# A change to a kernel

A Trainium2 kernel in raw Bass. Each change is traced through the code before it is run; then its result is given, and at the end why.

## The inputs

From the reference program:

~~~python
D_MODEL = 1024
BATCH = 1
SEQ = 512
DEPTH = 1
DEC_BATCH = 8
DEC_SEQ = 4
PAST_LEN = 2048
PAGE_SIZE = 128
HEAD_DIM = 64
POOL_WINDOWS = (2, 4, 8, 16)
POOL_GROUP = D_MODEL // 16
POOL_WIDTH = POOL_GROUP * len(POOL_WINDOWS)
POOL_BUF = max(POOL_WINDOWS) - 1
NSA_HEADS = D_MODEL // 128
NSA_KV_HEADS = 2
NSA_HPG = NSA_HEADS // NSA_KV_HEADS
NSA_WIDTH = NSA_HEADS * HEAD_DIM
KV_WIDTH = 2 * NSA_KV_HEADS * HEAD_DIM
CMP_BLOCK = 32
CMP_STRIDE = 16
SLC_BLOCK = 64
SLC_TOPK = 16
WINDOW = 512
SEL_Q_BLOCK = 32
WIN_Q_BLOCK = 128
MEM_TOKENS = 256
MEM_HEADS = 4
MEM_WIDTH = MEM_HEADS * HEAD_DIM
NUM_BUCKETS = 32
MAX_DISTANCE = 128
N_EXPERTS = 32
TOP_K = 4
D_FF = D_MODEL
SWIGLU_ALPHA = 1.702
SWIGLU_LIMIT = 7.0
MOE_BLOCK = 64
N_BRANCH = 3
EPS = 1e-6
IN_SPLITS = (POOL_WIDTH, NSA_WIDTH, MEM_WIDTH, KV_WIDTH, KV_WIDTH, KV_WIDTH, 3 * NSA_HEADS, N_BRANCH * D_MODEL)
D_IN = sum(IN_SPLITS)
SCALE = HEAD_DIM ** -0.5
kernel_name = "hybrid_pool_nsa_memxattn_moe_step"
~~~

The reference program's inputs, by name, type and shape:

~~~text
x_prompt: float32 [1, 512, 1024]
x_sample: float32 [8, 4, 1024]
cache_cmp_kv: float32 [1, 160, 128, 2, 2, 64]
cache_slc_kv: float32 [1, 160, 128, 2, 2, 64]
cache_win_kv: float32 [1, 8, 512, 2, 2, 64]
cache_mem_kv: float32 [1, 8, 256, 2, 4, 64]
state_pool: float32 [1, 8, 15, 256]
page_table: int32 [8, 16]
mem_prompt: float32 [1, 256, 1024]
rel_bias: float32 [32, 8]
norm1_g: float32 [1, 1024]
w_in: float32 [1, 1024, 4888]
nsa_qk_norm: float32 [1, 4, 64]
mem_qk_norm: float32 [1, 2, 64]
cmp_w: float32 [1, 2, 32, 64, 64]
cmp_pe: float32 [1, 2, 32, 64]
pool_w: float32 [1, 4, 64, 64]
pool_scale: float32 [1, 256]
mem_norm_g: float32 [1, 1024]
w_mem_kv: float32 [1, 1024, 512]
w_up_pool: float32 [1, 256, 1024]
w_up_nsa: float32 [1, 512, 1024]
w_up_mem: float32 [1, 256, 1024]
w_out: float32 [1, 1024, 1024]
norm2_g: float32 [1, 1024]
router_w: float32 [1, 1024, 32]
router_b: float32 [1, 32]
w_gu: float32 [1, 32, 1024, 2048]
b_gu: float32 [1, 32, 2048]
w_down: float32 [1, 32, 1024, 1024]
b_down: float32 [1, 32, 1024]
~~~

## The kernel

This version passes the check below. Parts that the changes do not touch are left out, as marked.

~~~python
import math
from contextlib import ExitStack
import numpy as np
import concourse.bass as bass
from concourse import mybir
F32 = mybir.dt.float32
BF16 = mybir.dt.bfloat16
I32 = mybir.dt.int32
U32 = mybir.dt.uint32
ALU = mybir.AluOpType
ACT = mybir.ActivationFunctionType
AX = mybir.AxisListType.X
D = 1024
# ... lines 14 to 17 left out
NT = 5
ROWS = [128, 128, 128, 128, 32]
KD = D // 128
# ... lines 21 to 38 left out
QSCALE = HD ** -0.5
HALF = NTOK // 2
TOPK = 4
SLOTS = 96
GROUPS_E = SLOTS // 32
# ... lines 44 to 51 left out
ALPHA = 1.702
LIMIT = 7.0
def shape_constants():
# ... lines 55 to 116 left out
    spread = np.zeros((SLOTS, GROUPS_E, 128), np.float32)
    for g in range(GROUPS_E):
# ... lines 119 to 180 left out
def build_program(nc, i, o, stop_after=99):
    ctx = ExitStack()
    with ctx:
        of_phase = []
        def sem(name):
            of_phase.append(nc.alloc_semaphore(name=name))
            return of_phase[-1]
# ... lines 188 to 196 left out
        psum = ctx.enter_context(nc.psum_tensor("psum", [128, 8, 512], F32))
        cursor = [0]
        def take(*dims, dt=F32):
            n = int(np.prod(dims))
            words = n if dt in (F32, I32, U32) else -(-n // 2)
            at = arena[:, cursor[0]:cursor[0] + words]
            cursor[0] += words + words % 2
            assert cursor[0] <= 53000, cursor[0]
            if dt != F32:
                at = at.bitcast(dt)[:, 0:n]
            if len(dims) == 1:
                return at
            names = "abcd"[:len(dims)]
            return at.rearrange(f"p ({' '.join(names)}) -> p {' '.join(names)}",
                                **{n_: d_ for n_, d_ in zip(names, dims)})
        def bank(b, n=1):
            return psum[:, b] if n == 1 else psum[:, b:b + n]
# ... lines 214 to 369 left out
        with nc.Block() as block:
# ... lines 371 to 440 left out
            def _(act):
# ... lines 442 to 444 left out
                for n in range(7):
# ... lines 446 to 448 left out
                    act.activation(root[0:r, n:n + 1], sumsq[0:r, n:n + 1], ACT.Sqrt, bias=eps[0:r],
                                   scale=1.0 / D).then_inc(s_root, 1)
                def evacuate(n):
# ... lines 452 to 456 left out
                    for c, (a, b) in enumerate(CH):
                        act.wait_ge(s_zp, 4 * n + c + 1)
                        act.activation(zt[0:r, n % 2, a:b], bank(2 + c)[0:r, 0:b - a], ACT.Copy).then_inc(s_ze, 1)
                def evacuate_mem(m):
                    act.wait_ge(s_zp, 21 + m)
                    act.activation(zm[:, m], bank(2 + m), ACT.Copy).then_inc(s_ze, 1)
                def roots(n):
                    r = rows_of(n)
                    act.wait_ge(s_ss, n + 1)
                    act.activation(rt16[0:r], ss16[0:r], ACT.Sqrt, bias=eps[0:r], scale=1.0 / HD).then_inc(s_rt, 1)
                def heads_out(n):
# ... lines 468 to 470 left out
                    act.activation(qT[:, :, t], bank(6)[:, 0:4 * r].rearrange("p (a b) -> p a b", a=4), ACT.Copy,
                                   scale=QSCALE).then_inc(s_te, 1)
                    act.wait_ge(s_tq, 2 * n + 2)
                    b7 = bank(7)[:, 0:4 * r].rearrange("p (a b) -> p a b", a=4)
                    act.activation(qmT[:, :, t], b7[:, 0:2], ACT.Copy, scale=QSCALE).then_inc(s_te, 1)
                    act.activation(ksT[:, t], b7[:, 2], ACT.Copy).then_inc(s_te, 1)
                    act.activation(kwT[:, t], b7[:, 3], ACT.Copy).then_inc(s_te, 1)
                def keys_out(m):
                    act.wait_ge(s_tq, 11 + m)
                    act.activation(kmT[:, :, 128 * m:128 * m + 128],
                                   bank(7)[:, 0:256].rearrange("p (a b) -> p a b", a=2), ACT.Copy).then_inc(s_te, 1)
                for n in range(NT):
# ... lines 483 to 485 left out
                    act.activation(gates[0:ROWS[n], n], zt[0:ROWS[n], n % 2, 1536:WTOK], ACT.Sigmoid).then_inc(s_gn, 1)
# ... lines 487 to 494 left out
                def table_out(h):
                    act.wait_ge(s_tb, h + 1)
                    act.activation(table[h], table_psum(h), ACT.Copy).then_inc(s_ta, 1)
                act.wait_ge(s_uz, 1)
                for k in range(2):
                    act.wait_ge(s_up, 2 * k + 1)
                    act.activation(u_prompt[:, k, 16:16 + HALF], bank(2 + 2 * k)[:, 0:HALF], ACT.Copy).then_inc(s_ue, 1)
                    if k == 0:
                        act.wait_ge(s_bc, 1)
                        act.activation(bias_cmp_p.rearrange("p h m -> p m h"),
                                       bank(0)[:, 0:8 * SHIFTS].rearrange("p (m h) -> p m h", h=8), ACT.Copy).then_inc(s_bce, 1)
                    act.wait_ge(s_up, 2 * k + 2)
                    b = bank(3 + 2 * k)
                    act.activation(u_prompt[:, k, 16 + HALF:], b[:, 0:NP_TOK - HALF], ACT.Copy).then_inc(s_ue, 1)
                    act.activation(u_sample[:, k, :, 16:], b[:, NP_TOK - HALF:HALF].rearrange("p (s t) -> p s t", t=TS),
                                   ACT.Copy).then_inc(s_ue, 1)
                    act.activation(u_new[:, k], b[:, NP_TOK - HALF:HALF], ACT.Copy).then_inc(s_ue, 1)
                    for h in (1, 3, 4) if k == 0 else (5, 6, 7):
                        table_out(h)
                for k in range(2):
                    act.wait_ge(s_ht, k + 1)
                    act.activation(u_sample[:, k, :, 1:16], bank(6 + k)[:, 0:120].rearrange("p (s t) -> p s t", t=15),
                                   ACT.Copy).then_inc(s_he, 1)
                act.wait_ge(s_ht, 3)
                act.activation(u_rows[0:15, 0], bank(0)[0:15, 0:256], ACT.Copy).then_inc(s_he, 1)
                act.wait_ge(s_ht, 4)
                act.activation(u_rows[0:32, 1], bank(1)[0:32, 0:256], ACT.Copy).then_inc(s_he, 1)
                for h in range(2):
                    for k in range(2):
                        act.wait_ge(s_pp, 2 * h + k + 1)
                        act.activation(oT_pool[:, k, h * HALF:(h + 1) * HALF], bank(2 + 2 * k + h)[:, 0:HALF], ACT.Copy,
                                       scale=psc[:, k:k + 1]).then_inc(s_po, 1)
            @block.vector
            def _(dve):
# ... lines 529 to 533 left out
                def norm(n):
# ... lines 535 to 539 left out
                    dve.tensor_scalar(xn[0:r, n % 2], src(n), rinv[0:r, n:n + 1], None, ALU.mult).then_inc(s_xn, 1)
                def to_hT(n):
                    r = rows_of(n)
                    g = g1c if n < NT else gmc
                    for h in range(2):
                        dve.wait_ge(s_tp, 2 * n + h + 1)
                        dve.tensor_tensor(dstT(n)[:, 4 * h:4 * h + 4], bank(h)[:, 0:4 * r].rearrange("p (a b) -> p a b", a=4),
                                          g[:, 4 * h:4 * h + 4].unsqueeze(2).to_broadcast([128, 4, r]),
                                          ALU.mult).then_inc(s_hT, 1)
                def head_norm(n):
# ... lines 550 to 559 left out
                    link(dve.tensor_tensor(zh, zh, ri16[0:r, 0:heads].unsqueeze(2).to_broadcast([r, heads, HD]), ALU.mult))
                    dve.tensor_tensor(z, z, g, ALU.mult).then_inc(s_zn, 1)
# ... lines 562 to 578 left out
                dve.tensor_scalar(row_index, pages, float(PAGE // SUB), cols[:, 1:2], ALU.mult,
# ... lines 580 to 588 left out
                for k in range(2):
# ... lines 590 to 597 left out
                    link(dve.tensor_tensor(a[:, 16:W], a[:, 16:W], inv_count[:, k], ALU.mult))
                    dve.tensor_tensor(dT[:, k, 0:NP_TOK], a[:, 16:W], u[:, 16:W], ALU.subtract).then_inc(s_dT, 1)
                dve.wait_ge(s_he, 2)
                for k in range(2):
# ... lines 602 to 610 left out
                    for h in range(2):
                        q = slice(64 * h, 64 * h + 64)
                        link(dve.tensor_scalar(z_[q, :, 16:WS], y_[q, :, 16:WS], 1.0 / (2, 4, 8, 16)[2 * k + h], None, ALU.mult))
# ... lines 614 to 616 left out
            def _(pool):
                pool.wait_ge(s_rel, 48)
                bf16_parts(linked(pool, s_rp, [0]), pool, rel_parts, rel_rest, rel_part)
                for n in range(NT + 2):
# ... lines 621 to 625 left out
                    if n < NT:
                        pool.wait_ge(s_ze, 4 * n + 2)
                        z = zt[0:r, n % 2, 0:D]
                        pool.tensor_tensor(zsq[0:r], z, z, ALU.mult).then_inc(s_sq, 1)
# ... lines 630 to 632 left out
                    else:
                        pool.wait_ge(s_ze, 16 + n)
                        z = zm[:, n - NT, 0:256]
                        pool.tensor_tensor(zsq[:, 0:256], z, z, ALU.mult).then_inc(s_sq, 1)
# ... lines 637 to 842 left out
        with nc.Block() as block:
# ... lines 844 to 888 left out
            def _(act):
                act.wait_ge(s_pb, 1)
                for r in range(2):
                    q = slice(64 * r, 64 * r + 64)
                    act.activation(pe_bias[q, :], bank(7)[q, 0:4].rearrange("p (c r) -> p r c", r=2)[:, r],
                                   ACT.Copy).then_inc(s_pbe, 1)
                act.wait_ge(s_pbe, 2)
                cp = lambda a, b: act.activation(a, b, ACT.Copy)
                def after(s):
# ... lines 898 to 902 left out
                    act.activation(v_cmp[0:n, s], bank(6)[0:n, 128:256], ACT.Copy).then_inc(s_vcm, 1)
                    act.wait_ge(s_ksum, s + 1)
                    act.activation(kc_rt[0:n], kc_ss[0:n], ACT.Sqrt, bias=eps[0:n], scale=1.0 / HD).then_inc(s_kr, 1)
                    act.wait_ge(s_kt, s + 1)
                    act.activation(kcT[:, s, 0:n], bank(7)[:, 0:n], ACT.Copy).then_inc(s_kc, 1)
# ... lines 908 to 925 left out
            def _(dve):
# ... lines 927 to 930 left out
                def after(s):
# ... lines 932 to 939 left out
                    link(dve.tensor_tensor(heads(kn[0:n]), heads(bank(6)[0:n, 0:128]),
                                           kc_ri[0:n].unsqueeze(2).to_broadcast([n, 2, HD]), ALU.mult))
                    dve.tensor_tensor(kn[0:n], kn[0:n], gain_kc[0:n], ALU.mult).then_inc(s_kn, 1)
# ... lines 943 to 1025 left out
        C, M, S, W_ = range(4)
# ... lines 1027 to 1055 left out
        with nc.Block() as block:
# ... lines 1057 to 1088 left out
            def _(act):
                copy = lambda a, b: act.activation(a, b, ACT.Copy)
# ... lines 1091 to 1094 left out
                def exponentials(kind, r, out, in_, at_max, at_sum, scale=-1.0):
                    return act.activation(out, in_, ACT.Exp, bias=stats[:, r, at_max:at_max + 1], scale=scale,
# ... lines 1097 to 1116 left out
                def heads_out(r):
                    filled(act, 6, "o", r)
                    for g in range(2):
                        q = slice(64 * g, 64 * g + 64)
                        rows = bank(6)[q, 0:128].rearrange("d (s p g t) -> d g p s t", s=4, p=4, g=2)[:, g]
                        ins = act.activation(oT_nsa[q, :, NP_TOK + 16 * r:NP_TOK + 16 * r + 16].rearrange("d p (s t) -> d p s t", s=4),
                                             rows, ACT.Copy)
                    ins.then_inc(free[6], 1)
                def memory_out(r):
                    b = bank_of("om", r)
                    filled(act, b, "om", r)
                    for mp in range(2):
                        for m2 in range(2):
                            q = slice(64 * m2, 64 * m2 + 64)
                            rows = bank(b)[q, 128 * mp:128 * mp + 128].rearrange("d (s m t) -> d m s t", s=4, t=4)
                            ins = act.activation(oT_mem[q, mp, NP_TOK + 16 * r:NP_TOK + 16 * r + 16].rearrange("d (s t) -> d s t", s=4),
                                                 rows[:, 2 * mp + m2], ACT.Copy)
# ... lines 1134 to 1154 left out
            def _(dve):
# ... lines 1156 to 1194 left out
                def compressed(r):
                    dve.wait_ge(d_ex, exp_no(C, r))
                    link(dve.reciprocal(stats[:, r, 2:3], stats[:, r, 1:2]))
                    dve.tensor_scalar(p_cmp[:, r, 0:NCMP_S], p_cmp[:, r, 0:NCMP_S], stats[:, r, 2:3], None, ALU.mult).then_inc(d_pn, 1)
# ... lines 1199 to 1207 left out
                def choose(r):
# ... lines 1209 to 1217 left out
                    dve.tensor_scalar(k[:, 3], k[:, 3], NEG, None, ALU.mult).then_inc(d_pk, 1)
                def first_rows(r):
                    filled(dve, 2 + r, "cv", r)
                    dve.tensor_scalar(o_rows[:, r], bank(2 + r)[:, 0:128], gate_rows[:, r, 0:1], None, ALU.mult).then_inc(free[2 + r], 1)
# ... lines 1222 to 1228 left out
                def memory_rows(r):
# ... lines 1230 to 1232 left out
                    dve.tensor_scalar(om_rows[:, r], bank(b)[:, 0:256], stats[:, r, 5:6], None, ALU.mult).then_inc(free[b], 1)
# ... lines 1234 to 1261 left out
                def selected_rows(r):
                    dve.wait_ge(d_ex, exp_no(S, r))
                    link(dve.reciprocal(stats[:, r, 13:14], stats[:, r, 12:13]))
                    link(dve.tensor_tensor(stats[:, r, 13:14], gate_rows[:, r, 1:2], stats[:, r, 13:14], ALU.mult))
                    filled(dve, 2 + r, "sv", r)
                    emptied(dve, 3 - r, "wv", r)
                    dve.scalar_tensor_tensor(o_rows[:, r], bank(2 + r)[:, 0:128], stats[:, r, 13:14], o_rows[:, r], ALU.mult,
                                             ALU.add).then_inc(free[2 + r], 1)
                def window_rows(r):
# ... lines 1271 to 1273 left out
                    link(dve.tensor_tensor(stats[:, r, 20:21], gate_rows[:, r, 2:3], stats[:, r, 20:21], ALU.mult))
                    filled(dve, 3 - r, "wv", r)
                    emptied(dve, 2 + r, "cv", r)
                    dve.scalar_tensor_tensor(o_rows[:, r], bank(3 - r)[:, 0:128], stats[:, r, 20:21], o_rows[:, r], ALU.mult,
# ... lines 1278 to 1327 left out
            def _(pe):
# ... lines 1329 to 1338 left out
                def small(r):
                    b = 2 + r
                    to_fill(pe, b, "small", r)
                    for s, rows in enumerate(rows_of_seq):
                        pe.matmul(bank(b)[rows, 0:NCMP_S], q_rows[:, 4 * r + s], kcT[:, 4 * r + s, 0:NCMP_S],
                                  start=True, stop=True, tile_position=(0, 32 * s))
# ... lines 1345 to 1367 left out
                def score(n):
# ... lines 1369 to 1373 left out
                    if kind == M:
                        for mp in range(2):
                            for s, rows in enumerate(rows_of_seq):
                                mm = pe.matmul(bank(b)[rows, 0:MEM], qm_rows[:, mp, 4 * r + s], kT(n, s)[:, 256 * mp:256 * mp + 256],
                                               start=(mp == 0), stop=(mp == 1), tile_position=(0, 32 * s))
                    else:
                        for s, rows in enumerate(rows_of_seq):
                            mm = pe.matmul(bank(b)[rows], q_rows[:, 4 * r + s], kT(n, s), start=True, stop=True,
                                           tile_position=(0, 32 * s))
# ... lines 1383 to 1387 left out
                def compressed_rows(r):
                    emptied(pe, 4 + r, "c", r)
                    to_fill(pe, 2 + r, "cv", r)
                    for s, rows in enumerate(rows_of_seq):
                        mm = pe.matmul(bank(2 + r)[rows, 0:128], pT_c[0:NCMP_S, r, rows], v_cmp[0:NCMP_S, 4 * r + s],
                                       start=True, stop=True, tile_position=(0, 32 * s))
# ... lines 1394 to 1404 left out
                def memory_rows(r):
# ... lines 1406 to 1408 left out
                    for a in range(2):
                        for s, rows in enumerate(rows_of_seq):
                            mm = pe.matmul(bank(b)[rows, 0:256], pT_m[:, a, rows], mem_rows[:, s, 512 * a + 256:512 * a + 512],
                                           start=(a == 0), stop=(a == 1), tile_position=(0, 32 * s))
# ... lines 1413 to 1423 left out
                def selected_rows(r):
                    to_fill(pe, 2 + r, "sv", r)
                    for a in range(SUB + 1):
# ... lines 1427 to 1431 left out
                        for s, rows in enumerate(rows_of_seq):
                            lhs, v = (probT[:, a, rows], cache_at(r, s)[:, 256 * a + 128:256 * a + 256]) if a < SUB else \
                                     (probT[0:32, 16, rows], v_slc[0:32, 4])
                            mm = pe.matmul(bank(2 + r)[rows, 0:128], lhs, v, start=(a == 0), stop=(a == SUB),
                                           tile_position=(0, 32 * s))
# ... lines 1437 to 1445 left out
                def window_rows(r):
# ... lines 1447 to 1449 left out
                    for a in range(5):
                        for s, rows in enumerate(rows_of_seq):
                            lhs, v = (pT_w[:, 128 * a:128 * a + 128][:, rows], window_of(r)[:, s, 256 * a + 128:256 * a + 256]) if a < 4 else \
                                     (pT_wn[0:32, rows], v_win[0:32, 4])
                            mm = pe.matmul(bank(3 - r)[rows, 0:128], lhs, v, start=(a == 0), stop=(a == 4),
                                           tile_position=(0, 32 * s))
# ... lines 1456 to 1566 left out
        with nc.Block() as block:
# ... lines 1568 to 1580 left out
            def _(pool):
                for i_q, (n, p) in enumerate(q_steps):
# ... lines 1583 to 1585 left out
                    if kind == MEMB:
                        pool.tensor_tensor(mem_probs(n), mem_probs(n), c[:, 0:4].unsqueeze(2).to_broadcast([128, 4, MEM]),
                                           ALU.mult).then_inc(a_pr, 1)
                    elif kind == CMP:
                        pool.tensor_tensor(compact(n), compact(n), c.rearrange("q (g p) -> q g p", g=2).unsqueeze(3)
                                           .to_broadcast([128, 2, 4, NCMP_P]), ALU.mult).then_inc(a_pr, 1)
                    else:
                        w = 128 * (t + 1)
                        for g in range(2):
                            rows = probs[:, n % RING, 4 * g + p, 0:w]
                            ins = pool.tensor_scalar(rows, rows, c[:, g:g + 1], None, ALU.mult)
                        ins.then_inc(a_pr, 1)
            @block.scalar
            def _(act):
                copy = lambda a, b, **k: act.activation(a, b, ACT.Copy, **k)
# ... lines 1601 to 1616 left out
                def exponentials(i_q):
# ... lines 1618 to 1629 left out
                    else:
                        w = 128 * (t + 1)
                        for g in range(2):
                            rows = probs[:, n % RING, 4 * g + p, 0:w]
                            act.wait_ge(a_sc, 2 * i_q + g + 1)
                            act.activation(rows, rows, ACT.Exp, bias=top[:, g:g + 1], scale=-1.0,
# ... lines 1636 to 1644 left out
            def _(dve):
# ... lines 1646 to 1689 left out
                def scales(i_q):
# ... lines 1691 to 1699 left out
                    elif kind == CMP:
# ... lines 1701 to 1703 left out
                        dve.tensor_tensor(c.rearrange("q (g p) -> q g p", g=2), tot.rearrange("q (g p) -> q g p", g=2),
                                          gate[:, 0], ALU.mult).then_inc(a_rc, 1)
                    else:
                        link(dve.reciprocal(tot[:, 0:2], tot[:, 0:2]))
                        dve.tensor_tensor(c[:, 0:2], tot[:, 0:2], gate[:, 1 + kind, :, p], ALU.mult).then_inc(a_rc, 1)
# ... lines 1709 to 1718 left out
            def _(pe):
# ... lines 1720 to 1766 left out
                def values(j):
# ... lines 1768 to 1773 left out
                    if kind == MEMB:
                        for mp in range(2):
                            for a in range(2):
                                for m2 in range(2):
                                    at = 256 + 64 * (2 * mp + m2)
                                    mm = pe.matmul(out_bank(n)[64 * m2:64 * m2 + 64, 128 * mp:128 * mp + 128],
                                                   zm[:, a, at:at + 64], probT_p[:, j % 2, m2, 128 * (2 * mp + a):128 * (2 * mp + a) + 128],
                                                   start=(a == 0), stop=(a == 1), tile_position=(0, 64 * m2))
                    elif kind == CMP:
                        for g in range(2):
                            mm = pe.matmul(out_bank(n)[64 * g:64 * g + 64], v_cmp[0:NCMP_P, NS, 64 * g:64 * g + 64],
                                           probT_p[0:NCMP_P, j % 2, g], start=True, stop=False, tile_position=(0, 64 * g))
                    else:
                        v = (v_slc, v_win)[kind]
                        for g in range(2):
                            mm = pe.matmul(out_bank(n)[64 * g:64 * g + 64], v[:, a, 64 * g:64 * g + 64], probT_p[:, j % 2, g],
                                           start=False, stop=(kind == WIN and a == t), tile_position=(0, 64 * g))
# ... lines 1791 to 1801 left out
        slot_from = take(NBLK + 1, GROUPS_E, dt=U32)
        slot_row = take(NBLK + 1, GROUPS_E, dt=U32)
        slot_gate = take(NBLK + 1, GROUPS_E)
# ... lines 1805 to 1807 left out
        b_parts = take(2048, dt=BF16)
# ... lines 1809 to 1827 left out
        before = take(128)
# ... lines 1829 to 1849 left out
        spread = take(GROUPS_E, 128)
# ... lines 1851 to 1870 left out
        xg = take(GROUPS_E, 256)
# ... lines 1872 to 1903 left out
        with nc.Block() as block:
            @block.sync
            def _(sp):
                sp.dma_start(w_up, i["w_up"].rearrange("(k p) n -> p k n", p=128)).then_inc(g_wu, 16)
                for u in range(6, 24):
# ... lines 1909 to 1911 left out
                    if u == 6:
                        sp.dma_start(w_out, i["w_out"].rearrange("(k p) n -> p k n", p=128)).then_inc(g_wo, 16)
                        for dst, src in ((router_w, i["router_w"].rearrange("(k p) n -> p k n", p=128)),
# ... lines 1915 to 1917 left out
                                         (spread[0:SLOTS], i["c_spread"].rearrange("p (g n) -> p g n", g=GROUPS_E))):
# ... lines 1919 to 1937 left out
            def _(pool):
                pool.wait_ge(r_bg, 48)
                bf16_parts(linked(pool, r_bp, [0]), pool, b_parts, bg, bf_r)
# ... lines 1941 to 1946 left out
                link(pool.tensor_tensor(hot_gate.rearrange("p n k e -> p (n k) e"), hot.rearrange("p n k e -> p (n k) e"),
                                        g4.rearrange("p n k -> p (n k)").unsqueeze(2).to_broadcast([128, NT * TOPK, NE]),
                                        ALU.mult))
# ... lines 1950 to 1952 left out
            def _(act):
                for u in range(24):
# ... lines 1955 to 1958 left out
                    act.activation(two(sig[:, s]), psum[:, 4 * s:4 * s + 2, 0:HALF], ACT.Sigmoid).then_inc(g_sg, 1)
                for n in range(NT):
# ... lines 1961 to 1966 left out
                    act.activation(root[0:r, n:n + 1], sumsq[0:r, n:n + 1], ACT.Sqrt, bias=eps[0:r], scale=1.0 / D
# ... lines 1968 to 1970 left out
                for n, (cols_n, b) in enumerate(((512, 2), (NTOK - 512, 3))):
                    act.wait_ge(r_gmt, n + 1)
                    act.activation(gmT[0:32, 512 * n:512 * n + cols_n], bank(b)[0:32, 0:cols_n], ACT.Copy).then_inc(r_gme, 1)
            @block.vector
            def _(dve):
                link = linked(dve, s_d5, [0])
                for u in range(24):
# ... lines 1978 to 1982 left out
                    dve.tensor_tensor(two(dst), psum[:, 4 * s + 2:4 * s + 4, 0:HALF], two(sig[:, s]), ALU.mult).then_inc(g_pr, 1)
# ... lines 1984 to 1995 left out
                def norm2(n):
# ... lines 1997 to 2004 left out
                    dve.scalar_tensor_tensor(x2n[0:r, n % 2], x[0:r, n], rinv[0:r, n:n + 1], g2_row[0:r], ALU.mult, ALU.mult
# ... lines 2006 to 2049 left out
                link(dve.tensor_tensor(g4, eg, eg_sum.unsqueeze(2).to_broadcast([128, NT, TOPK]), ALU.mult))
# ... lines 2051 to 2055 left out
                link(dve.tensor_tensor_scan(ends, ones[:, 0:NE], nblk, 0.0, ALU.mult, ALU.add))
                link(dve.tensor_tensor(base_, ends, nblk, ALU.subtract))
                link(dve.tensor_scalar(base_, base_, 1024.0, None, ALU.mult))
# ... lines 2059 to 2066 left out
                for n in range(NT):
                    ins = dve.tensor_tensor(hot_any[:, n], hot[:, n], comb[:, n].unsqueeze(1).to_broadcast([128, TOPK, NE]),
                                            ALU.mult)
# ... lines 2070 to 2080 left out
                link(dve.scalar_tensor_tensor(flat(slot_f), flat(over_f), -float(SLOTS), flat(slot_f), ALU.mult, ALU.add))
                for n in range(NT):
# ... lines 2083 to 2090 left out
                    link(dve.tensor_tensor(hot_blk[0:r, s, :, 0], hot_blk[0:r, s, :, 1], wide(token1[0:r, n], NBLK + 1), ALU.mult))
                    dve.tensor_tensor(hot_blk[0:r, s, :, 1], hot_blk[0:r, s, :, 1], wide(g4[0:r, n], NBLK + 1), ALU.mult
# ... lines 2093 to 2099 left out
                link(dve.tensor_scalar(is_pad[0:SLOTS], slots, 0.0, FAR + 1.0, ALU.is_equal, ALU.mult))
# ... lines 2101 to 2103 left out
                wide_rows = bank(0)[:, 0:GROUPS_E * 2 * (NBLK + 1)].rearrange("p (g v b) -> p v b g", g=GROUPS_E, v=2)
                dve.tensor_copy(slot_gate, wide_rows[:, 1])
                link(dve.tensor_scalar(slot_row, wide_rows[:, 0], 4.0, cols[:, 4:5], ALU.mult, ALU.add))
                dve.tensor_scalar(slot_from, slot_row, 4095, None, ALU.bitwise_and)
            @block.tensor
            def _(pe):
# ... lines 2110 to 2136 left out
                        for k in range(KD):
                            mm = pe.matmul(bank(2 * (n % 2) + h)[0:r], mixT[:, k, 128 * n:128 * n + r],
                                           w_out[:, k, 512 * h:512 * h + 512], start=(k == 0), stop=(k == KD - 1))
                        mm.then_inc(x_p, 1)
                def router(n):
                    r, s = ROWS[n], n % 2
                    pe.wait_ge(x_n, n + 1)
                    for h in range(2):
                        if n:
                            pe.wait_ge(x_te, 2 * n - 1 + h)
                        for k in range(4):
                            mm = pe.transpose(bank(4 + h)[:, k * r:(k + 1) * r], x2n[0:r, s, (4 * h + k) * 128:(4 * h + k + 1) * 128],
                                              ident[0:r, 0:r])
                        mm.then_inc(x_tp, 1)
                def logits(n):
                    r, s = ROWS[n], n % 2
                    pe.wait_ge(x_te, 2 * n + 2)
                    if n:
                        pe.wait_ge(x_le, n)
                    for k in range(KD):
                        mm = pe.matmul(bank(6)[0:r, 0:NE], hT2[:, s, k, 0:r], router_w[:, k], start=(k == 0),
                                       stop=(k == KD - 1))
                    mm.then_inc(x_lg, 1)
                mix_out(0)
                mix_out(1)
                for n in range(NT):
                    if n + 2 < NT:
                        mix_out(n + 2)
                    router(n)
                    logits(n)
                pe.wait_ge(r_mk, 1)
                pe.wait_ge(x_a, 2 * NT)
                for n in range(NT):
                    mm = pe.matmul(bank(4)[:, 0:NE], ones_b[0:ROWS[n]], mask[0:ROWS[n], n], start=(n == 0), stop=(n == NT - 1))
                mm.then_inc(r_cnt, 1)
                for n in range(NT):
                    for m in range(n + 1):
                        w = before_b[0:ROWS[m]] if m == n else ones_b
                        mm = pe.matmul(bank(5)[:, 32 * n:32 * n + 32], w, mask[0:ROWS[m], m], start=(m == 0), stop=(m == n))
                mm.then_inc(r_rank, 1)
                pe.wait_ge(r_eb, 1)
                pe.matmul(bank(6)[:, 64:65 + NBLK], ebw[0:NBLK + 1], ident[0:NBLK + 1, 0:NBLK + 1], start=True, stop=True
                          ).then_inc(r_ebp, 1)
                pe.wait_ge(r_gm, 3)
                for n in range(NT):
                    r = ROWS[n]
                    out = bank(2)[0:32, 128 * n:128 * n + r] if n < 4 else bank(3)[0:32, 0:r]
                    mm = pe.transpose(out, gmat[0:r, n], ident[0:r, 0:r])
                    if n >= 3:
                        mm.then_inc(r_gmt, 1)
                for n in range(NT):
                    r = ROWS[n]
                    pe.wait_ge(r_hs, n + 1)
                    for k in range(TOPK):
                        mm = pe.matmul(bank(7)[0:SLOTS, 128:130 + 2 * NBLK], hot_slot[0:r, n % 2, k],
                                       hot_blk[0:r, n % 2, k].rearrange("p v b -> p (v b)"),
                                       start=(n == k == 0), stop=(n == NT - 1 and k == TOPK - 1))
                    mm.then_inc(r_hu, 1)
                pe.wait_ge(r_sp, 1)
                for g in range(GROUPS_E):
                    mm = pe.matmul(bank(0)[:, 2 * (NBLK + 1) * g:2 * (NBLK + 1) * (g + 1)], spread[0:SLOTS, g],
                                   slot_pair[0:SLOTS].rearrange("p v b -> p (v b)"), start=True, stop=True)
                mm.then_inc(r_sq, 1)
        phase_over()
        cursor[0] = tail_base + 2 * KD * D + KD * NTOK + GROUPS_E * 256
# ... lines 2202 to 2209 stand in the diff
        cur_gate = take(4)
        assert cursor[0] <= routing_base
        G = GROUPS_E
        e_ix = sem("e_ix")
# ... lines 2214 to 2219 stand in the diff
        e_sg = sem("e_sg")
        e_d = sem("e_d")
        e_a = sem("e_a")
        e_aT = sem("e_aT")
        e_y = sem("e_y")
        e_ir = sem("e_ir")
        e_yc = sem("e_yc")
        e_out = [sem(f"e_out{g}") for g in range(G)]
        e_sent = sem("e_sent")
        p_bd, p_be = sem("p_bd"), sem("p_be")
        p_x = sem("p_x")
        y_x = sem("y_x")
        y_lo = [sem(f"y_lo{n}") for n in range(NT)]
        y_hi = [sem(f"y_hi{n}") for n in range(NT)]
        y_pair = sem("y_pair")
        y_add = sem("y_add")
        y_done = sem("y_done")
        p_out = sem("p_out")
        USES = PER_BLOCK - 2
        PE_ONLY = (mybir.EngineType.PE,)
        ORDER = [NT - 1] + list(range(NT - 1))
        GU_K = RING_W // 2048
        DN_K = RING_W // D
        gu_w = lambda slot: ring[slot].rearrange("p (k h n) -> p k h n", k=GU_K, h=2)
        dn_w = lambda slot: ring[slot].rearrange("p (k n) -> p k n", k=DN_K)
        four = lambda n: arena[:, ring_at[n]:ring_at[n] + 4096].rearrange("p (k n) -> p k n", k=TOPK)
        x_end = lambda n: arena[:, ring_at[5 + n // 4] + D * (n % 4):ring_at[5 + n // 4] + D * (n % 4) + D]
        out_p = o["y_prompt"][0]
        out_s = o["y_sample"].rearrange("s t d -> (s t) d")
        slot_of = lambda u, t: (PER_BLOCK * u + t) % WRING
        turn_of = lambda u, t: (PER_BLOCK * u + t) // WRING
        def used(eng):
            return eng.value_load(n_used[0:1, 0:1], min_val=1, max_val=NBLK)
        h_quarters = scr_h.rearrange("t (j n) -> (t j) n", j=4)
        y_quarters = y_of.rearrange("k t (j n) -> (k t j) n", j=4)
        def gu_bank(g):
            return bank(g)
        def dn_half(g):
            return bank(3 + g)[:, 0:256]
        with nc.Block() as block:
            @block.sync
            def _(sp):
                blocks = used(sp)
                sp.wait_ge(e_sent, 1)
                with sp.Fori(0, NBLK // UNROLL) as i3:
                    for u in range(UNROLL):
                        with sp.If(UNROLL * i3 + (u + 1) < blocks):
                            e = sp.value_load(e_row[0:1, bass.ds(UNROLL * i3 + (u + 1), 1)], min_val=0, max_val=NE - 1)
                            for t in range(PER_BLOCK):
                                slot = slot_of(u + 1, t)
                                was, last = divmod(PER_BLOCK * (u + 1) + t - WRING, PER_BLOCK)
                                if last == GU_PARTS - 1:
                                    sp.wait_ge(e_gu, UNROLL * G * i3 + (G * (was + 1) + G))
                                elif last == PER_BLOCK - 1:
                                    sp.wait_ge(e_y, UNROLL * G * i3 + (G * (was + 1) + G))
                                else:
                                    sp.wait_ge(e_use, UNROLL * USES * i3 + (USES * (was + 1) + last + 1 - (last >= GU_PARTS)))
                                if u == 0 and slot * RING_W // 4096 == 8:
                                    sp.wait_ge(p_x, 16 * NT)
                                sp.dma_start(ring[slot], weights(bass.ds(e, 1), t)).then_inc(e_in[slot], 16)
                            sp.nop()
                        with sp.Else():
                            sp.nop()
                sp.wait_ge(e_y, blocks * G + G)
                for n in ORDER:
                    sp.dma_start(x_end(n)[0:ROWS[n]], scr_x[128 * n:128 * n + ROWS[n]]).then_inc(y_x, 16)
                for g in range(G):
                    sp.wait_ge(e_out[g], blocks * 16)
                for n in ORDER:
                    r = ROWS[n]
                    sp.dma_start(four(n)[0:r, 0:2], y_of[0:2, 128 * n:128 * n + r].rearrange("k t n -> t k n")
                                 ).then_inc(y_lo[n], 16)
                    sp.dma_start(four(n)[0:r, 2:4], y_of[2:4, 128 * n:128 * n + r].rearrange("k t n -> t k n")
                                 ).then_inc(y_hi[n], 16)
                for m, n in enumerate(ORDER):
                    r = ROWS[n]
                    sp.wait_ge(y_done, m + 1)
                    sp.dma_start(out_p[128 * n:128 * n + 128] if r == 128 else out_s, x_end(n)[0:r]).then_inc(p_out, 16)
                sp.wait_ge(p_out, 16 * NT)
            @block.gpsimd
            def _(pool):
                def gather(b):
                    pool.tensor_copy(row_from[:, 0:G].unsqueeze(1), slot_from[:, bass.ds(b, 1)]).then_inc(e_ix, 1)
                    pool.wait_ge(e_ix, b + 1)
                    for g in range(G):
                        pool.sem_inc(e_sent, 1)
                        pool.indirect_dma_start(xg[:, g], None, h_quarters, bass.IndirectOffsetOnAxis(row_from[:, g:g + 1], 0),
                                                bounds_check=4 * NTOK - 1, oob_is_err=False).then_inc(e_g, 16)
                blocks = used(pool)
                gather(0)
                with pool.Fori(0, NBLK // 9) as nine:
                    with pool.If(9 * nine < blocks):
                        with pool.Fori(0, 9) as one:
                            b = 9 * nine + one
                            with pool.If(b < blocks):
                                pool.wait_ge(e_xT, b + 1)
                                gather(b + 1)
                                pool.tensor_copy(cur_gate[:, 0:G].unsqueeze(1), slot_gate[:, bass.ds(b, 1)]).then_inc(e_ir, 1)
                                pool.tensor_copy(row_to[:, 0:G].unsqueeze(1), slot_row[:, bass.ds(b, 1)]).then_inc(e_ir, 1)
                                pool.wait_ge(e_ir, 2 * b + 2)
                                for g in range(G):
                                    pool.wait_ge(e_yc, G * b + G + g + 1)
                                    pool.sem_inc(e_sent, 1)
                                    pool.indirect_dma_start(y_quarters, bass.IndirectOffsetOnAxis(row_to[:, g:g + 1], 0),
                                                            y_rows[:, g], None, bounds_check=4 * 1024 * TOPK - 1, oob_is_err=False
                                                            ).then_inc(e_out[g], 16)
                                for g in range(G):
                                    pool.wait_ge(e_out[g], 16 * b + 16)
                            with pool.Else():
                                pool.nop()
                    with pool.Else():
                        pool.nop()
                pool.wait_ge(e_g, blocks * (16 * G) + 16 * G)
                for m, n in enumerate(ORDER[:-1]):
                    r = ROWS[n]
                    pool.wait_ge(y_hi[n], 16)
                    pool.tensor_tensor(four(n)[0:r, 2], four(n)[0:r, 2], four(n)[0:r, 3], ALU.add).then_inc(y_pair, 1)
            @block.scalar
            def _(act):
                act.sem_inc(e_yc, G)
# ... lines 2340 to 2345 stand in the diff
                        with act.Fori(0, 9) as one:
                            b = 9 * nine + one
# ... lines 2348 to 2358 stand in the diff
                    with act.Else():
                        act.nop()
            @block.vector
            def _(dve):
# ... lines 2363 to 2369 stand in the diff
                    for h in range(2):
                        r = ROWS[n]
                        dve.wait_ge(p_bd, 2 * n + h + 1)
                        sl = x[0:r, n, 512 * h:512 * h + 512]
                        dve.tensor_tensor(sl, bank((2 * n + h) % 8)[0:r], sl, ALU.add).then_inc(p_be, 1)
                blocks = used(dve)
                with dve.Fori(0, NBLK // 9) as nine:
                    with dve.If(9 * nine < blocks):
# ... lines 2378 to 2393 stand in the diff
                                    dve.transpose(actT[:, g], act_h[:, g]).then_inc(e_aT, 1)
                                to_xgT(b + 1)
                                dve.nop()
                            with dve.Else():
                                dve.nop()
                    with dve.Else():
                        dve.nop()
                dve.wait_ge(y_x, 16 * NT)
                link = linked(dve, y_add, [0])
                for m, n in enumerate(ORDER):
                    r = ROWS[n]
                    dve.wait_ge(y_lo[n], 16)
                    for k in range(2):
                        link(dve.tensor_tensor(x_end(n)[0:r], x_end(n)[0:r], four(n)[0:r, k], ALU.add))
                    if m < NT - 1:
                        dve.wait_ge(y_pair, m + 1)
                    else:
                        dve.wait_ge(y_hi[n], 16)
                        link(dve.tensor_tensor(x_end(n)[0:r], x_end(n)[0:r], four(n)[0:r, 3], ALU.add))
                    dve.tensor_tensor(x_end(n)[0:r], x_end(n)[0:r], four(n)[0:r, 2], ALU.add).then_inc(y_done, 1)
            @block.tensor
            def _(pe):
                def into(g, k, slot, part):
# ... lines 2417 to 2424 stand in the diff
                    for t in range(GU_PARTS, PER_BLOCK):
                        slot = slot_of(u, t)
                        if g == 0:
                            pe.wait_ge(e_in[slot], 16 * (UNROLL * PER_BLOCK // WRING) * i3 + (16 * turn_of(u, t) + 16))
                        for part in range(DN_K):
                            k = DN_K * (t - GU_PARTS) + part
                            for j in range(4):
                                mm = pe.matmul(dn_half(g)[32 * j:32 * j + 32], actT[:, g, 32 * k:32 * k + 32],
                                               dn_w(slot)[:, part, 256 * j:256 * j + 256], start=(k == 0), stop=(k == KD - 1),
                                               tile_position=(0, 32 * j))
                        if g == G - 1 and t < PER_BLOCK - 1:
                            mm.then_inc(e_use, 1)
                    mm.then_inc(e_y, 1)
                for n in range(NT):
                    for h in range(2):
                        r = ROWS[n]
                        if n == NT - 1:
# ... lines 2442 to 2447 stand in the diff
                blocks = used(pe)
                with nc.Fori(0, NBLK // 9, engines=PE_ONLY, hint_back_edge=True) as nine:
                    with pe.If(9 * nine < blocks):
                        with nc.Fori(0, 9 // UNROLL, engines=PE_ONLY, hint_back_edge=True) as three:
                            i3 = (9 // UNROLL) * nine + three
                            for u in range(UNROLL):
# ... lines 2454 to 2467 stand in the diff
                                        for g in range(G):
                                            for part in range(GU_K):
                                                mm = into(g, GU_K * t + part, slot, part)
                                            if t == GU_PARTS - 1:
                                                mm.then_inc(e_gu, 1)
                                        if t < GU_PARTS - 1:
# ... lines 2474 to 2479 stand in the diff
                    with pe.Else():
                        pe.nop()
def kernel(**inputs):
    import concourse.bacc as bacc
    from concourse.bass_utils import run_bass_kernel_spmd
    arrays = lay_out({k: np.asarray(v) for k, v in inputs.items()})
    arrays.update(shape_constants())
    nc = bacc.Bacc("TRN2", target_bir_lowering=False, num_devices=1)
    ins = {k: nc.dram_tensor(f"in_{k}", v.shape, mybir.dt.from_np(v.dtype), kind="ExternalInput").ap()
           for k, v in arrays.items()}
    outs = {k: nc.dram_tensor(f"out_{k}", shape, F32, kind="ExternalOutput").ap() for k, shape in OUTPUTS.items()}
    build_program(nc, ins, outs)
    done = run_bass_kernel_spmd(nc, [{f"in_{k}": v for k, v in arrays.items()}], core_ids=[0])
    return tuple(done.results[0][f"out_{k}"] for k in OUTPUTS)
~~~

## The check

Each version is built for the chip and then run in the instruction-level simulator with its race detector on. The run must end, and the outputs must be finite and agree with the reference within bounds. A version can fail by a data race, a semaphore race, a deadlock, NaN or inf, wrong values, a read of memory that it has not written, or a refusal by the build. The simulator fills memory that was never written with NaN and refuses most reads of bytes that still belong to an earlier tile.

## Change 1, to the kernel above

~~~diff
--- before.py
+++ after.py
@@ -2202,8 +2202,10 @@
         row_from, row_to = take(4, dt=U32), take(4, dt=U32)
         xgT = take(GROUPS_E, 256)
         bias_of = take(32, dt=BF16)
-        gate_c = take(GROUPS_E, 256)
-        up_c = take(GROUPS_E, 256)
+        gu_c = take(GROUPS_E, 512)
+        gate_c = lambda g: gu_c[:, g, 0:256]
+        up_c = lambda g: gu_c[:, g, 256:512]
+        bias_sb = take(512)
         act_h = take(GROUPS_E, 256)
         actT = take(GROUPS_E, 256)
         y_rows = take(GROUPS_E, 256)
@@ -2214,6 +2216,7 @@
         e_g = sem("e_g")
         e_xT = sem("e_xT")
         e_bs = sem("e_bs")
+        e_bb, e_bc, e_ba = sem("e_bb"), sem("e_bc"), sem("e_ba")
         e_use = sem("e_use")
         e_gu = sem("e_gu")
         e_c = sem("e_c")
@@ -2340,6 +2343,10 @@
                 for n in range(NT):
                     act.wait_ge(p_be, 2 * n + 2)
                     act.dma_start(scr_x[128 * n:128 * n + ROWS[n]], x[0:ROWS[n], n]).then_inc(p_x, 16)
+                def bias_in(b):
+                    act.wait_ge(e_bb, b + 1)
+                    act.activation(bias_sb, bank(6), ACT.Copy).then_inc(e_bc, 1)
+                bias_in(0)
                 blocks = used(act)
                 with act.Fori(0, NBLK // 9) as nine:
                     with act.If(9 * nine < blocks):
@@ -2348,11 +2355,14 @@
                             with act.If(b < blocks):
                                 for g in range(G):
                                     act.wait_ge(e_c, 2 * G * b + 2 * g + 1)
-                                    act.activation(act_h[:, g], gate_c[:, g], ACT.Sigmoid, scale=ALPHA).then_inc(e_sg, 1)
+                                    act.activation(act_h[:, g], gate_c(g), ACT.Sigmoid, scale=ALPHA).then_inc(e_sg, 1)
                                 act.wait_ge(e_ir, 2 * b + 2)
                                 for g in range(G):
                                     act.wait_ge(e_y, G * b + G + g + 1)
                                     act.activation(y_rows[:, g], dn_half(g), ACT.Copy, scale=cur_gate[:, g:g + 1]).then_inc(e_yc, 1)
+                                    if g == 0:
+                                        act.wait_ge(e_c, 2 * G * b + 2 * G)
+                                        bias_in(b + 1)
                                 act.nop()
                             with act.Else():
                                 act.nop()
@@ -2363,7 +2373,9 @@
                 def to_xgT(b):
                     dve.wait_ge(e_g, 16 * G * b + 16 * G)
                     dve.transpose(xgT.rearrange("p g n -> p (g n)"), xg.rearrange("p g n -> p (g n)")).then_inc(e_xT, 1)
+                def to_bias_of(b):
                     dve.tensor_copy(bias_of[0:96], e_match[0:96, bass.ds(b, 1)].to_broadcast([96, 32])).then_inc(e_bs, 1)
+                to_bias_of(0)
                 for n in range(NT):
                     if n == 3:
                         to_xgT(0)
@@ -2378,16 +2390,22 @@
                         with dve.Fori(0, 9) as one:
                             b = 9 * nine + one
                             with dve.If(b < blocks):
+                                dve.wait_ge(e_bb, b + 1)
+                                to_bias_of(b + 1)
                                 for g in range(G):
                                     dve.wait_ge(e_gu, G * b + G + g + 1)
-                                    dve.tensor_scalar(gate_c[:, g], gu_bank(g)[:, 0:256], LIMIT, None, ALU.min).then_inc(e_c, 1)
-                                    dve.tensor_scalar(up_c[:, g], gu_bank(g)[:, 256:512], LIMIT, -LIMIT, ALU.min, ALU.max).then_inc(e_c, 1)
+                                    if g == 0:
+                                        dve.wait_ge(e_bc, b + 1)
+                                    dve.tensor_tensor(gu_c[:, g], gu_bank(g), bias_sb, ALU.add).then_inc(e_ba, 1)
+                                    dve.wait_ge(e_ba, G * b + g + 1)
+                                    dve.tensor_scalar(gate_c(g), gate_c(g), LIMIT, None, ALU.min).then_inc(e_c, 1)
+                                    dve.tensor_scalar(up_c(g), up_c(g), LIMIT, -LIMIT, ALU.min, ALU.max).then_inc(e_c, 1)
                                     dve.wait_ge(e_c, 2 * G * b + 2 * g + 2)
-                                    dve.scalar_tensor_tensor(up_c[:, g], up_c[:, g], 1.0, gate_c[:, g], ALU.add, ALU.mult
+                                    dve.scalar_tensor_tensor(up_c(g), up_c(g), 1.0, gate_c(g), ALU.add, ALU.mult
                                                              ).then_inc(e_d, 1)
                                     dve.wait_ge(e_d, G * b + g + 1)
                                     dve.wait_ge(e_sg, G * b + g + 1)
-                                    dve.tensor_tensor(act_h[:, g], act_h[:, g], up_c[:, g], ALU.mult).then_inc(e_a, 1)
+                                    dve.tensor_tensor(act_h[:, g], act_h[:, g], up_c(g), ALU.mult).then_inc(e_a, 1)
                                     dve.wait_ge(e_a, G * b + g + 1)
                                     if g == 0:
                                         dve.wait_ge(e_y, G * b + G)
@@ -2417,8 +2435,16 @@
                     for j in range(4):
                         mm = pe.matmul(gu_bank(g)[32 * j:32 * j + 32].rearrange("p (h n) -> p h n", h=2),
                                        xgT[:, g, 32 * k:32 * k + 32], gu_w(slot)[:, part, :, 256 * j:256 * j + 256],
-                                       start=False, stop=(k == KD - 1), tile_position=(0, 32 * j))
+                                       start=(k == 0), stop=(k == KD - 1), tile_position=(0, 32 * j))
                     return mm
+                def bias_out(b):
+                    pe.wait_ge(e_bs, b + 1)
+                    pe.wait_ge(e_bc, b)
+                    for j in range(4):
+                        mm = pe.matmul(bank(6)[32 * j:32 * j + 32].rearrange("p (h n) -> p h n", h=2), bias_of[0:96],
+                                       b_parts[0:96].rearrange("p (h n) -> p h n", h=2)[:, :, 256 * j:256 * j + 256],
+                                       start=True, stop=True, tile_position=(0, 32 * j))
+                    mm.then_inc(e_bb, 1)
                 def down(b, g, i3, u):
                     pe.wait_ge(e_aT, G * b + g + 1)
                     pe.wait_ge(e_yc, G * b + g + 1)
@@ -2442,6 +2468,13 @@
                             pe.wait_ge(p_be, h + 1)
                         pe.matmul(bank((2 * n + h) % 8)[0:r], gmT[0:32, 128 * n:128 * n + r],
                                   b_down[0:32, 512 * h:512 * h + 512], start=True, stop=True).then_inc(p_bd, 1)
+                pe.wait_ge(e_bs, 1)
+                pe.wait_ge(p_be, 2 * NT)
+                for j in range(4):
+                    mm = pe.matmul(bank(6)[32 * j:32 * j + 32].rearrange("p (h n) -> p h n", h=2), bias_of[0:96],
+                                   b_parts[0:96].rearrange("p (h n) -> p h n", h=2)[:, :, 256 * j:256 * j + 256],
+                                   start=True, stop=True, tile_position=(0, 32 * j))
+                mm.then_inc(e_bb, 1)
                 pe.sem_inc(e_use, USES)
                 pe.sem_inc(e_gu, G)
                 pe.sem_inc(e_y, G)
@@ -2454,14 +2487,6 @@
                                 b = UNROLL * i3 + u
                                 with pe.If(b < blocks):
                                     pe.wait_ge(e_xT, b + 1)
-                                    pe.wait_ge(e_bs, b + 1)
-                                    if u == 0:
-                                        pe.wait_ge(p_be, 2 * NT)
-                                    for g in range(G):
-                                        for j in range(4):
-                                            pe.matmul(gu_bank(g)[32 * j:32 * j + 32].rearrange("p (h n) -> p h n", h=2), bias_of[0:96],
-                                                      b_parts[0:96].rearrange("p (h n) -> p h n", h=2)[:, :, 256 * j:256 * j + 256],
-                                                      start=True, stop=False, tile_position=(0, 32 * j))
                                     for t in range(GU_PARTS):
                                         slot = slot_of(u, t)
                                         pe.wait_ge(e_in[slot], 16 * (UNROLL * PER_BLOCK // WRING) * i3 + (16 * turn_of(u, t) + 16))
@@ -2474,6 +2499,8 @@
                                             mm.then_inc(e_use, 1)
                                     for g in range(G):
                                         down(b, g, i3, u)
+                                        if g == 0:
+                                            bias_out(b + 1)
                                     pe.nop()
                                 with pe.Else():
                                     pe.nop()
~~~

### Trace

**1. The diff, hunk by hunk.**
- Allocation: `gate_c` and `up_c` (2 × 3·256 words) become `gu_c` (3·512 words) with two lambdas. `bias_sb = take(512)` is new.
- Semaphores `e_bb`, `e_bc`, `e_ba` are new.
- ACT: `bias_in(b)` copies bank 6 to `bias_sb`. It runs once before the loop and once per block after the g = 0 output copy.
- DVE: the `bias_of` copy leaves `to_xgT` for `to_bias_of`, run before the n loop and at the top of each block. Bias is now added by a `tensor_tensor` into `gu_c`, and the clamps work in place.
- PE `into`: `start=(k == 0)`. `bias_out(b)` writes bank 6 after `down(b, 0)`, and a first copy stands before the loop.
- PE loop: the bias matmuls into `gu_bank(g)` go, along with the waits on `e_bs` and on `p_be`.

**2. Space.** `gu_c` equals the old pair, 1536 words, so growth is 512 words (2 KiB per partition). The guard is `assert cursor[0] <= routing_base`. The lines giving `tail_base` and `routing_base` are left out, so the total cannot be formed. If the assert holds, `bias_sb` stays below the routing data. A residual risk of refusal remains.

**3. Does each gate/up bank still start its sum correctly?** The bias matmul used to carry `start=True`. Now `into` at t = 0, part 0 gives k = `GU_K*0 + 0` = 0 and start true. For each j the output is `gu_bank(g)[32j:32j+32]`, 2 × 256 = 512 columns, the whole bank in one quadrant. The Trainium skill's PSUM page says that the first matmul's flag clears bits over the bank for the quadrants written, so j = 1 does not touch j = 0's bits. Every column of the quadrant is overwritten at k = 0 and accumulated for k = 1..7. No stale value survives.

**4. What did the removed waits protect?**
- `p_be >= 2*NT` kept gate/up matmuls off banks that DVE still read. The residual bias used `bank((2*n + h) % 8)`, indices 0..9, banks 0..7 then 0, 1. The new prelude has `pe.wait_ge(p_be, 2 * NT)` before the loop, on the same queue, so it covers banks 0 to 6.
- `e_bs` guarded `bias_of`, which only the bank 6 matmuls now read. Both copies wait on it.

**5. Prelude order.** DVE runs `to_bias_of(0)` first, giving e_bs = 1, then the n loop, which stops at n = 3 in `to_xgT(0)` for e_g ≥ 48. Pool's `gather(0)` supplies that without any PE wait. PE issues its ten residual matmuls, and DVE ends with p_be = 10. PE passes both waits and writes bank 6, e_bb = 1. ACT, after its `p_be` waits and x stores, passes `e_bb >= 1`, copies, and sets e_bc = 1. Nothing loops back.

**6. Block 0 by hand, G = 3.** DVE waits e_bb ≥ 1 and writes `bias_of` for block 1, e_bs = 2. The matmuls that read the old contents have completed, since e_bb sits on the last one and the skill says matmuls complete in program order. PE fills banks 0..2, taking e_gu from 3 to 6. DVE at g = 0 waits e_gu ≥ 4 and e_bc ≥ 1, adds, and waits e_ba ≥ 1. Clamps give e_c = 2, the wait for 2 passes, and e_d = 1 follows. ACT's sigmoid waits e_c ≥ 1, then e_sg = 1. DVE continues to e_a = 1 and e_aT = 1, and does g = 1, 2 with e_ba 2, 3 and e_c 4, 6.
PE does `down(0, 0)` (e_yc starts at 3), e_y = 4. `bias_out(1)` needs e_bs ≥ 2 and e_bc ≥ 1, both met, then e_bb = 2. ACT after `y_rows[:, 0]` waits e_c ≥ 6, then e_bb ≥ 2, and overwrites `bias_sb`, e_bc = 2.

**7. Can ACT's mid-output waits close a cycle?** ACT stops at e_c ≥ 6(b+1) while holding back outputs g = 1 and 2. DVE needs for its clamps only e_gu, e_sg, e_e-free local counts and, at g = 0, `e_y >= G*b + G`. All three sigmoids precede ACT's stop. PE's `down(b, 1)` needs `e_yc >= G*b + 2`, which the preceding block supplied. `bias_out(b+1)` needs e_bc ≥ b + 1, posted in block b−1 or the prelude. Pool waits on e_yc but nobody in this chain waits for Pool's later work. There is no cycle.

**8. Is `bias_sb` overwritten while DVE reads it?** All three adds precede e_c = 6(b+1), each fenced by its own `e_ba` wait before the clamp that posts e_c. The write follows that count. The next read in block b+1 waits e_bc ≥ b + 2, exactly the new copy's count. In block 5 this is e_c ≥ 36, e_bb ≥ 7, then e_bc = 7, and block 6 waits for 7.

**9. `gu_c` reuse.** The add of block b+1 overwrites gate columns read by ACT's sigmoid and by DVE's product. DVE waited on `e_sg` and `e_d` for that g in block b. The up columns are last read by the `act_h` product, fenced by `e_a`. In-place clamps have identical input and output patterns, so there is no shifted overlap. The sigmoid and DVE's later product both only read gate columns.

**10. Gate/up banks across blocks.** `into` for b+1 waits e_xT ≥ b + 2. That transpose follows all the e_ba and e_a waits of block b on DVE, so the adds' PSUM reads have finished. Bank 6 is separate from 0..2 and 3..5. In the loop PE writes it only after e_bc, and ACT reads it only after e_bb, so no collision window exists there.

**11. Operand legality.** The add has one PSUM input, one SBUF input and an SBUF fp32 output, all [128, 512]. The bank 6 matmuls have the removed ones' shape: 96-row bf16 operands, 32 columns, positions (0, 32j), 512 output columns. ACT reading a full fp32 bank into SBUF is legal.

**12. Last block.** With b = blocks − 1, `to_bias_of(b + 1)` reads `e_match` at column `blocks`, the same index that the old `to_xgT(b + 1)` read. One extra `bias_out(blocks)` and one extra `bias_in` follow, and their counts are met. The result is never added. SP reuses the ring only after e_y reaches blocks·G + G, posted after `bias_out` on PE.

**13. Value.** Bias depends on the block's expert, not on g, and every row of a 32-row strip gets columns 256j onward. One `bias_sb` therefore serves all groups. Adding it after the sum changes only fp32 rounding.

**14. Weighing.** No ordering or value fault was found. The riskiest new access is ACT's overwrite of `bias_sb` for the next block, closed by `act.wait_ge(e_c, 2 * G * b + 2 * G)`. The remaining doubt is the unseen room for 512 words. The forecast is that the version should pass.

Verdict before the run: it passes the check (chance of passing: 87 in 100).

### Result

The version passed the check. It also gave the right result on a Trainium2 chip.

## Why change 1 passed

A near version failed with a data race:

~~~text
PsumBankConflict: PSUM bank conflict (core 0): PE WRITE(psum) and the earlier DVE READ(psum) both use PSUM bank 0, partitions 0-31, and nothing orders them: the earlier instruction is DVE instruction #735 and engine PE is only synchronized with DVE instructions through #734.
Prior Instruction I-7049 : DVE TensorTensor wait:S[p_bd]>=9 out=[dt.float32@arena_set+4352:[[53000, 32], [1, 512]]] in=[dt.float32@psum_set:[[4096, 32], [1, 512]], dt.float32@arena_set+4352:[[53000, 32], [1, 512]]] op=AluOpType.add  update:S[p_be]++1
[cut]
~~~

From that version to this one:

~~~diff
--- before.py
+++ after.py
@@ -2470,5 +2470,5 @@
                                   b_down[0:32, 512 * h:512 * h + 512], start=True, stop=True).then_inc(p_bd, 1)
                 pe.wait_ge(e_bs, 1)
-                pe.wait_ge(p_be, 8)
+                pe.wait_ge(p_be, 2 * NT)
                 for j in range(4):
                     mm = pe.matmul(bank(6)[32 * j:32 * j + 32].rearrange("p (h n) -> p h n", h=2), bias_of[0:96],
~~~

The easiest place to break is the handover of PSUM banks from the residual adds to the expert loop. The ten residual matmuls use `bank((2 * n + h) % 8)`, so the last two, for n = 4, land in banks 0 and 1 again. The change removes `if u == 0: pe.wait_ge(p_be, 2 * NT)` from the block loop, and the first gate/up matmuls write banks 0 to 2. The other waits before them do not cover the last two adds: `to_xgT(0)` is issued before the adds of n = 3.

The new `pe.wait_ge(p_be, 2 * NT)` stands on PE before the loop and waits for all ten adds. The near version waited for 8 there. That covers the bank 6 read, which is the seventh add, but not the ninth and tenth. Its message names the ninth: DVE #735, waiting `S[p_bd]>=9` and reading bank 0, with PE synchronized only through #734. The printed part of the message gives no id for the PE write; it is likely a first gate/up matmul into bank 0.

The rule is the PSUM page's: two engines must not access one bank and quadrant at once.

The per-block handovers hold too: `e_bb` and `e_bc` order bank 6, `e_ba` with `e_c` order `bias_sb`, and `e_xT` orders the reuse of banks 0 to 2.

The trace in hindsight. The forecast was right. Step 4 decided it: it listed banks 0..7 then 0, 1 and closed them with the prelude wait for `2 * NT`.

Step 7 is false in "nobody in this chain waits for Pool's later work": ACT's `act.wait_ge(e_ir, 2 * b + 2)` needs Pool increments queued behind Pool's `e_yc` waits of block b − 1. Those are earlier outputs, so there is still no cycle. Its list of what DVE needs is not complete either, despite its "only": DVE also waits for `e_bb` and `e_bc` to reach b + 1, both posted in block b − 1 or the prelude.

Step 12 is false in "SP reuses the ring only after e_y reaches blocks·G + G": inside its loop SP already refills slots on `e_gu`, `e_use` and `e_y` waits.

Step 2 rested on left-out bases. The build passed, which settles the room for 512 words.

To carry over. When a wait is moved out of a loop because its matmuls were removed, list every bank the remaining matmuls write, with wraparound such as `% 8`, and check that the new count covers the last reader of each bank and not just of the newly used one.
